# A change to a kernel

A Trainium2 kernel in raw Bass. Each change is traced through the code before it is run; then its result is given, and at the end why.

## The inputs

From the reference program:

~~~python
D_MODEL = 1024
BATCH = 1
SEQ = 512
DEPTH = 1
HEAD_DIM = 64
HEADS_PER_GROUP = D_MODEL // 2 // HEAD_DIM
ATTN_PATTERN = ((128, 1), (512, 4), (2048, 16))
N_ATTN_GROUPS = len(ATTN_PATTERN)
ATTN_WIDTH = HEADS_PER_GROUP * HEAD_DIM
QKV_GROUP_WIDTH = N_ATTN_GROUPS * ATTN_WIDTH
BLK = 128
SSM_WIDTH = D_MODEL // 2
SSM_GROUP = 16
SSM_GROUPS = SSM_WIDTH // SSM_GROUP
SSM_STATE = 64
DT_MIN = 1e-3
DT_MAX = 1e-1
D_FF = ((8 * D_MODEL + 3 * 256 - 1) // (3 * 256)) * 256
EPS = 1e-6
IN_COLS = 3 * QKV_GROUP_WIDTH + SSM_WIDTH + 2 * D_MODEL
SPLIT_POINTS = (QKV_GROUP_WIDTH, 2 * QKV_GROUP_WIDTH, 3 * QKV_GROUP_WIDTH,
                3 * QKV_GROUP_WIDTH + SSM_WIDTH, 3 * QKV_GROUP_WIDTH + SSM_WIDTH + D_MODEL)
kernel_name = "hybrid_gated_dilated_attn_s5_swiglu"
_drawn_inputs = setup_inputs
def setup_inputs(seed: int = 0) -> dict:
    key = jax.random.key(seed)
    ks = jax.random.split(key, 24)
    f32 = jnp.float32
    def normal(k, shape, scale):
        return jax.random.normal(k, shape, f32) * scale
    n_idx = jnp.arange(SSM_STATE, dtype=f32)
    return {
        "x": normal(ks[0], (BATCH, SEQ, D_MODEL), 1.0),
        "g_mix": 1.0 + normal(ks[1], (DEPTH, D_MODEL), 0.02),
        "w_in": normal(ks[2], (DEPTH, D_MODEL, IN_COLS), D_MODEL ** -0.5),
        "g_q": 1.0 + normal(ks[3], (DEPTH, HEAD_DIM), 0.02),
        "g_k": 1.0 + normal(ks[4], (DEPTH, HEAD_DIM), 0.02),
        "w_attn_proj": normal(ks[5], (DEPTH, ATTN_WIDTH, D_MODEL), ATTN_WIDTH ** -0.5),
        "lambda_re": -0.5 + normal(ks[6], (DEPTH, SSM_GROUPS, SSM_STATE), 0.01),
        "lambda_im": math.pi * n_idx + normal(ks[7], (DEPTH, SSM_GROUPS, SSM_STATE), 0.01),
        "log_dt": jax.random.uniform(ks[8], (DEPTH, SSM_GROUPS), f32, math.log(DT_MIN), math.log(DT_MAX)),
        "b_re": normal(ks[9], (DEPTH, SSM_GROUPS, SSM_STATE, SSM_GROUP), (2 * SSM_GROUP) ** -0.5),
        "b_im": normal(ks[10], (DEPTH, SSM_GROUPS, SSM_STATE, SSM_GROUP), (2 * SSM_GROUP) ** -0.5),
        "c_re": normal(ks[11], (DEPTH, SSM_GROUPS, SSM_GROUP, SSM_STATE), (2 * SSM_STATE) ** -0.5),
        "c_im": normal(ks[12], (DEPTH, SSM_GROUPS, SSM_GROUP, SSM_STATE), (2 * SSM_STATE) ** -0.5),
        "d_skip": normal(ks[13], (DEPTH, SSM_WIDTH), 1.0),
        "w_glu_a": normal(ks[14], (DEPTH, SSM_WIDTH, D_MODEL), SSM_WIDTH ** -0.5),
        "w_glu_b": normal(ks[15], (DEPTH, SSM_WIDTH, D_MODEL), SSM_WIDTH ** -0.5),
        "w_out": normal(ks[16], (DEPTH, D_MODEL, D_MODEL), D_MODEL ** -0.5),
        "g_ffn": 1.0 + normal(ks[17], (DEPTH, D_MODEL), 0.02),
        "w_ffn_gate": normal(ks[18], (DEPTH, D_MODEL, D_FF), D_MODEL ** -0.5),
        "w_ffn_up": normal(ks[19], (DEPTH, D_MODEL, D_FF), D_MODEL ** -0.5),
        "w_ffn_down": normal(ks[20], (DEPTH, D_FF, D_MODEL), D_FF ** -0.5),
    }
def setup_inputs(seed=0):
    import zlib
    import numpy as np
    out = dict(_drawn_inputs(seed))
    spreads = {}
    factors = {'g_mix': 8.0,
     'g_q': 8.0,
     'g_k': 8.0,
     'lambda_re': 64.0,
     'lambda_im': 39.088,
     'log_dt': 39.408,
     'b_re': 55.128,
     'b_im': 56.256,
     'c_re': 55.448,
     'c_im': 55.392,
     'g_ffn': 3.942}
    for name, (base, spread) in spreads.items():
        noise = np.random.default_rng([zlib.crc32(name.encode()), seed]).standard_normal(out[name].shape)
        drawn = base * np.exp(spread * noise) if base else spread * noise
        out[name] = __import__('jax').numpy.asarray(drawn.astype(out[name].dtype))
    for name, factor in factors.items():
        out[name] = (out[name] * factor).astype(out[name].dtype)
    return out
~~~

## The kernel

This version passes the check below. Parts that the changes do not touch are left out, as marked.

~~~python
from contextlib import ExitStack
import numpy as np
import concourse.bass as bass
from concourse import mybir
F32 = mybir.dt.float32
F32R = mybir.dt.float32r
ALU = mybir.AluOpType
ACT = mybir.ActivationFunctionType
AX_X = mybir.AxisListType.X
P = 128
SEQ = 512
DM = 1024
TB = SEQ // P
KT = DM // P
HD = 64
NPAIR = 4
# ... lines 17 to 21 left out
NG = 32
NPR = NG // 2
CH = 16
CL = 8
# ... lines 26 to 32 stand in the diff
W_GATE = W_QK + 24
W_MIX = W_GATE + 16
W_OUT = W_MIX + 12
W_FFN = W_OUT + 8
# ... lines 37 to 47 left out
def build(nc, t):
    with ExitStack() as ctx:
        sems = {}
        def sem(name):
            if name not in sems:
                sems[name] = ctx.enter_context(nc.semaphore(name))
            return sems[name]
        def sb(stack, name, shape, dt=F32):
            return stack.enter_context(nc.sbuf_tensor(name, shape, dt))
# ... lines 57 to 62 left out
        ident = sb(ctx, "ident", [P, P])
# ... lines 64 to 74 left out
        def cut(arena, n, at=at):
# ... lines 76 to 101 left out
        uT = x_in_f[:, 0:4 * SEQ].rearrange("p (m x) -> p m x", m=4)
        w1T = x_in_f.rearrange("p (r q x) -> p r q x", r=2, q=NPR)
        aB = aB_f.rearrange("p (r q k c) -> p r q k c", r=2, q=NPR, k=CL)
# ... lines 105 to 113 left out
        turned = [aB_f[:, n * 1024:(n + 1) * 1024] for n in range(4)]
        ygelu = rot_f
        LR, LI, DT, ZR, ANG, KQ, RR, DEN, SQ, RD, MAG, M8, SIN, S2, COS, NR, T1, T2, CR, CI, ER, EI, FR, FI = range(24)
        sv = [states[:, n, :] for n in range(24)]
# ... lines 118 to 123 stand in the diff
        late_stack.close()
        off = lambda a, n: late[:, a:a + n]
        zt = off(0, 3072).rearrange("p (s n c) -> p s n c", s=6, n=TB)
        V_AT, V_STEP = 3072, 12544
        vt = [off(V_AT + b * V_STEP, 1536).rearrange("p (g n c) -> p g n c", g=3, n=TB) for b in range(2)]
        qT = off(4608, 1536).rearrange("p (g t) -> p g t", g=3)
# ... lines 130 to 143 stand in the diff
        xn2 = off(4096, 4096).rearrange("p (n c) -> p n c", n=TB)
        s_raw = off(8192, FT * SEQ).rearrange("p (m t) -> p m t", m=FT)
        sg = off(19456, 1024).rearrange("p (m t) -> p m t", m=2)
        oT = off(20480, 4096).rearrange("p (m t) -> p m t", m=KT)
        y_out = off(4096, 4096).rearrange("p (n c) -> p n c", n=TB)
        ps = ctx.enter_context(nc.psum_tensor("ps", [P, 8, 512], F32))
        z_d = nc.dram_tensor("z_d", (9, SEQ, AW), F32, kind="Internal").ap()
# ... lines 151 to 157 stand in the diff
        act_evac, dve_evac = sem("act_evac"), sem("dve_evac")
        misc_act, misc_dve = sem("misc_act"), sem("misc_dve")
        params_in, dsk_in = sem("params_in"), sem("dsk_in")
        x_loaded = [sem(f"x_loaded{n}") for n in range(TB)]
        first_in = sem("first_in")
        z_root, z_newton = sem("z_root"), sem("z_newton")
        zt_k_in, yT_in = sem("zt_k_in"), sem("yT_in")
        act_tab, dve_tab, pool_tab = sem("act_tab"), sem("dve_tab"), sem("pool_tab")
        sumsq_done, row_r_done, xn_done = sem("sumsq_done"), sem("row_r_done"), sem("xn_done")
        x_turned, hT_hi_done, hT_lo_done = sem("x_turned"), sem("hT_hi_done"), sem("hT_lo_done")
        c_turned = sem("c_turned")
        u_stored, uc_loaded = sem("u_stored"), sem("uc_loaded")
        z_stored, z_sq, z_sum, z_scaled, z_step = sem("z_stored"), sem("z_sq"), sem("z_sum"), sem("z_scaled"), sem("z_step")
        w1_filled, kall_done, kall_out = sem("w1_filled"), sem("kall_done"), sem("kall_out")
        k_stored, toep_in, xst_zeroed = sem("k_stored"), sem("toep_in"), sem("xst_zeroed")
        s_done, scan_step, xst_done, y_done = sem("s_done"), sem("scan_step"), sem("xst_done"), sem("y_done")
        y_stored, yT_hi_done, yT_lo_done = sem("y_stored"), sem("yT_hi_done"), sem("yT_lo_done")
# ... lines 175 to 200 stand in the diff
        AE_GLU, DE_GLU = AE_G + 8, DE_Z + 8
        DE_MIX = DE_GLU + 8
        DE_OUT = DE_MIX + 8
        AE_F, DE_F = AE_GLU + 2 * FB, DE_OUT + 2 * FB
        def wait_apart(eng, *waits):
            values = [eng.to_reg(value) for _, value in waits]
            eng.wait_ge(params_in, PARAMS)
            for (s, _), value in zip(waits, values):
                eng.wait_ge(s, value)
        def store_z(eng, sec, par):
            eng.dma_start(z_d[bass.ds(sec, 1)].rearrange("s (m p) c -> p (s m) c", p=P),
                          zs[:, bass.ds(par, 1)].rearrange("p b m c -> p (b m) c")).then_inc(z_stored, 16)
# ... lines 213 to 215 left out
        def in_cols(cc):
            return lambda j, h: t["w_in"][bass.ds((2 * j + h) * P, P), bass.ds(cc * 512, 512)]
# ... lines 218 to 220 left out
        def _(sp):
            def load(w, j, src, slot=None):
                if not (isinstance(w, int) and w < WRAW):
                    sp.wait_ge(w_lo_done, w - WRAW + 1)
                for h in range(2):
                    sp.dma_start(w_raw[:, j % WRAW, h * 512:(h + 1) * 512], src(j, h)).then_inc(raw_landed[j % WRAW], 16)
            for n in range(TB):
                sp.dma_start(x_in[:, n], t["x"][0, n * P:(n + 1) * P, :]).then_inc(x_loaded[n], 16)
                if n == 0:
                    sp.dma_start(ident[:, :], t["ident"]).then_inc(first_in, 16)
# ... lines 231 to 233 left out
            pin = lambda dst, src: sp.dma_start(dst, src).then_inc(params_in, 16)
# ... lines 235 to 260 left out
            for j in range(CL):
                sp.dma_start(uc[(CL - 1 - j) * CH:(CL - j) * CH], ug[:, :, j, :]).then_inc(uc_loaded, 16)
# ... lines 263 to 280 left out
            def load_rows(sec, dst, i, done):
                src = z_d[sec][:, bass.ds(i * P, P)]
                if sec % 3 == 0:
                    sp.dma_start(dst.rearrange("p (n c) -> p n c", n=TB), src.rearrange("(n p) c -> p n c", p=P)
                                 ).then_inc(done, 16)
                else:
                    v = src.rearrange("(m a b) c -> a m b c", a=4, b=4)
                    for b in range(4):
                        sp.dma_start(dst[:, b * P:(b + 1) * P], v[:, :, b]).then_inc(done, 16)
            def load_pair(i, sections):
                for s in sections:
                    load_rows(s, off(s * 512, 512), i, zt_qk_in if s < 4 else zt_k_in)
            def load_values(i):
                for g in range(3):
                    load_rows(6 + g, late[:, bass.ds((i % 2) * V_STEP + (V_AT + g * 512), 512)], i, zt_v_in)
            sp.wait_ge(z_stored, 16 * 8)
            load_pair(0, range(5))
# ... lines 298 to 312 stand in the diff
            w = W_MIX
            for mat, c in (("b", 0), ("a", 0), ("b", 1), ("a", 1), ("p", 0), ("p", 1)):
                src = t[{"b": "w_glu_b", "a": "w_glu_a", "p": "w_attn_proj"}[mat]]
                for j in range(2):
                    sp.wait_ge(w_lo_done, w - WRAW + 1)
                    for h in range(2):
                        sp.dma_start(w_raw[:, w % WRAW, h * 512:(h + 1) * 512],
                                     cols(src, c)(j, h)).then_inc(raw_landed[w % WRAW], 16)
                    w += 1
            for c in range(2):
# ... lines 323 to 329 stand in the diff
                    sp.wait_ge(w_lo_done, W_FFN - WRAW + 1 + j + 4 * f)
                    for h, name in enumerate(("w_ffn_gate", "w_ffn_up")):
                        sp.dma_start(w_raw[:, j, h * 512:(h + 1) * 512].rearrange("p (k c) -> p k c", k=2),
                                     t[name][2 * j * P:(2 * j + 2) * P, bass.ds(f * 256, 256)]
                                     .rearrange("(k p) c -> p k c", p=P)).then_inc(raw_landed[j], 16)
            def down(w, j, row):
                sp.wait_ge(w_lo_done, w - WRAW + 1)
                for h in range(2):
                    sp.dma_start(w_raw[:, j, h * 512:(h + 1) * 512],
                                 t["w_ffn_down"][bass.ds(row * P, P), h * 512:(h + 1) * 512]).then_inc(raw_landed[j], 16)
            with sp.Fori(0, FT // 4) as q:
# ... lines 341 to 349 left out
        def _(pool):
            n_tab = [0]
            def tab(ins):
                n_tab[0] += 1
                ins.then_inc(pool_tab, 1)
# ... lines 355 to 412 left out
            pool.wait_ge(misc_act, MA_C)
# ... lines 414 to 427 left out
            while n < NC:
                by = lambda a: a.unsqueeze(2).to_broadcast([P, NPR, n])
# ... lines 430 to 435 left out
            tab(pool.tensor_copy(m8row, sv[M8].unsqueeze(2).to_broadcast([P, NPR, NC])))
# ... lines 437 to 443 left out
            kg = k_d.rearrange("g c x -> c g x")
            for j in range(CL):
                n = (j + 1) * CH
# ... lines 447 to 481 stand in the diff
                    g = gate[:, 8 + 4 * c + m]
                    pool.tensor_tensor(g, g, sgb[:, m], ALU.mult).then_inc(glu_done, 1)
            for n in range(TB):
                pool.wait_ge(sumsq_done, 2 * TB + n + 1)
                tt(row_ss[:, n:n + 1], row_ss[:, n:n + 1], row_ss2[:, n:n + 1], ALU.add)
                row_root(n)
        def rounder(act):
            def hi(w, j):
# ... lines 490 to 493 left out
                nc.scalar.activation(w_hi[:, j % WSPL], w_raw[:, j % WRAW], ACT.Copy).then_inc(w_hi_done, 1)
            return hi
        def subtracter(dve):
            def lo(w, j):
                dve.wait_ge(w_hi_done, w + 1)
                nc.vector.tensor_tensor(w_lo[:, j % WSPL], w_raw[:, j % WRAW], w_hi[:, j % WSPL].bitcast(F32),
                                        ALU.subtract).then_inc(w_lo_done, 1)
            return lo
        @block.scalar
        def _(act):
# ... lines 504 to 507 left out
            for n in range(TB):
                act.wait_ge(x_loaded[n], 16)
                nc.scalar.activation(zs[:, n // 2, 2 * (n % 2):2 * (n % 2) + 2].rearrange("p a b -> p (a b)"),
                                     x_in[:, n], ACT.Square, accum_out=row_ss[:, n:n + 1]).then_inc(sumsq_done, 1)
            hi(0, 0)
            def gained(wave, g):
                for k in range(KT):
                    act.wait_ge(x_turned, KT * wave + k + 1)
                    nc.scalar.activation(hT_hi[:, k], ps[:, k], ACT.Copy, scale=g[:, k:k + 1]).then_inc(hT_hi_done, 1)
# ... lines 517 to 523 left out
            nc.scalar.activation(sv[M8], sv[ZR], ACT.Exp, scale=float(CL)).then_inc(act_tab, 1)
# ... lines 525 to 531 left out
            nc.scalar.activation(ctr_f[:, 0:256], ps[:, 4, 0:256], ACT.Copy).then_inc(misc_act, 1)
            nc.scalar.activation(ctr_f[:, 256:512], ps[:, 5, 0:256], ACT.Copy, scale=-1.0).then_inc(misc_act, 1)
            for m in (0, 2):
                act.wait_ge(gemm_steps, 4 * (W_V - 1) + m + 1)
                nc.scalar.activation(uT[:, m].rearrange("p (j c) -> p j c", j=CL),
                                     ps[:, m].rearrange("p (c j) -> p j c", j=CL), ACT.Copy).then_inc(act_evac, 1)
# ... lines 538 to 575 left out
            act.wait_ge(uc_loaded, 16 * CL)
            for f in (0, 2, 4, 6):
                act.wait_ge(w1_filled, f + 1)
                nc.scalar.activation(w1T[:, f // 4, f % 4 * 4:f % 4 * 4 + 4].rearrange("p q x -> p (q x)"),
                                     ps[:, 4 + f % 4], ACT.Copy).then_inc(misc_act, 1)
            act.wait_ge(kall_done, 1)
            nc.scalar.activation(kall_f[:, 0:512], ps[:, 4], ACT.Copy).then_inc(misc_act, 1)
# ... lines 583 to 589 left out
            for b in range(4):
                act.wait_ge(y_done, b + 1)
                nc.scalar.activation(ygelu[:, b * 512:(b + 1) * 512], ps[:, 4 + b], ACT.Gelu_apprx_tanh
                                     ).then_inc(misc_act, 1)
            with act.Fori(0, NPAIR // 2) as i2:
                for b in range(2):
                    i = i2 * 2 + b
                    hi(W_GATE + 1 + 4 * i, 1)
                    for g in range(3):
                        act.wait_ge(qk_turned, 6 * i + g + 1)
                        nc.scalar.activation(qT[:, g], ps[:, 4 + g], ACT.Copy, scale=gqk[:, 2:3]).then_inc(misc_act, 1)
                    for u in range(9):
                        if u < 8:
                            act.wait_ge(misc_dve, MD_S + md_scores(u) + MD_PAIR * i)
                            n, h = u // 2, u % 2
                            if u >= 2:
# ... lines 606 to 616 stand in the diff
                                                 yT_raw[:, bass.ds(i, 1)].rearrange("p m (i c) -> p (m c) i", i=CL),
                                                 ACT.Copy).then_inc(yT_hi_done, 1)
                        if u >= 1:
# ... lines 620 to 628 stand in the diff
                        evac(gate[:, bass.ds(i * 4 + m, 1)].rearrange("p b c -> p (b c)"), m, W_GATE + 3 + 4 * i, ACT.Sigmoid)
            w = W_MIX
            for c in range(2):
                hi(w + 1, w + 1)
                if c:
                    act.wait_ge(cmb_dve, 3)
# ... lines 635 to 640 stand in the diff
                hi(w + 3, w + 3)
# ... lines 642 to 649 stand in the diff
                for m in range(4):
                    act.wait_ge(mix_done, 4 * c + m + 1)
                    nc.scalar.activation(hT_hi[:, 4 * c + m], gate[:, 4 * c + m], ACT.Copy).then_inc(mix_hi_done, 1)
                w += 2
            def half_squares(c, sums):
                for n in range(TB):
                    act.wait_ge(dve_evac, DE_MIX + 4 * c + n + 1)
                    at = slice(c * 512, (c + 1) * 512)
                    nc.scalar.activation(xn2[:, n, at], x1[:, n, at], ACT.Square, accum_out=sums[:, n:n + 1]
# ... lines 659 to 672 left out
            def mid_hi(row, j, q):
                act.wait_ge(gemm_steps, 4 * (W_DOWN + j - 1) + 4 * q if isinstance(q, int) else 4 * (W_DOWN + j - 1) + 4 * q)
                nc.scalar.activation(yT_hi[:, j % 2], s_raw[:, bass.ds(row, 1)].rearrange("p b c -> p (b c)"),
                                     ACT.Copy).then_inc(s_hi_done, 1)
# ... lines 677 to 686 left out
        def _(dve):
            lo = subtracter(dve)
            V = nc.vector
            n_tab = [0]
            def tab(ins):
                n_tab[0] += 1
                ins.then_inc(dve_tab, 1)
# ... lines 694 to 793 left out
            def scan(ins, sync=True):
                n_scan[0] += 1
                ins.then_inc(scan_step, 1)
# ... lines 797 to 805 left out
            def to_states(r, half_step, op):
                for h in range(2):
                    rows = slice(64 * h, 64 * h + 64)
                    ins = V.tensor_tensor(xst[rows, r, :, h, 1:NC], cut_c(turned[r])[rows], cut_c(tmp)[rows], op)
                    if r == 0 or h == 0:
                        half_step(ins)
                    else:
                        ins.then_inc(xst_done, 1)
# ... lines 814 to 820 left out
            def turn_im():
                scan(V.tensor_tensor(zi, s_im, r_re, ALU.mult), False)
                V.tensor_tensor(tmp, s_re, r_im, ALU.mult).then_inc(misc_dve, 1)
                dve.wait_ge(misc_dve, MD_S)
                dve.wait_ge(scan_step, n_scan[0])
                scan(V.tensor_tensor(zi, zi, tmp, ALU.subtract))
            def scan_re():
                scan(V.tensor_tensor_scan(yr, m8row_f, zr, 0.0, ALU.mult, ALU.add))
            def scan_im():
                scan(V.tensor_tensor_scan(yi, m8row_f, zi, 0.0, ALU.mult, ALU.add))
            def back_re():
# ... lines 832 to 834 left out
                to_states(0, scan, ALU.subtract)
            def back_im():
                scan(V.tensor_tensor(cut_c(zi), cut_c(yi), cut_c(r_re), ALU.mult), False)
                scan(V.tensor_tensor(cut_c(tmp), cut_c(yr), cut_c(r_im), ALU.mult))
                to_states(1, scan, ALU.add)
            z_chunk(3, also=(turn_re, turn_im))
            z_chunk(4, also=(scan_re, scan_im))
# ... lines 842 to 852 stand in the diff
                    lo(W_GATE + 1 + 4 * i, 1)
                    for g in range(3):
# ... lines 855 to 871 stand in the diff
                            V.tensor_tensor(yT_lo[:, bass.ds(i, 1)].rearrange("p m (c i) -> p (m c) i", i=CL),
# ... lines 873 to 881 stand in the diff
            def step(ins, sync=True):
                n_cmb[0] += 1
# ... lines 884 to 893 stand in the diff
                dve.wait_ge(cmb_act, 1)
                for s in range(2):
                    step(V.tensor_tensor(cmb[:, 3, s], cmb[:, 1, s], stat(s, 1), ALU.mult), s == 1)
# ... lines 897 to 921 stand in the diff
                    dve.wait_ge(act_evac, AE_G + 4 * c + m + 1)
                    V.tensor_tensor(sgb[:, m], sgb[:, m], ps[:, m], ALU.mult).then_inc(dve_evac, 1)
                w += 4
            for c in range(2):
                lo(w + 1, w + 1)
                lo(w + 2, w + 2)
                for m in range(4):
# ... lines 929 to 933 left out
                    V.tensor_tensor(ga, ga, gate[:, 8 + 4 * c + m], ALU.add).then_inc(mix_done, 1)
                for m in range(4):
                    dve.wait_ge(mix_hi_done, 4 * c + m + 1)
                    V.tensor_tensor(hT_lo[:, 4 * c + m], gate[:, 4 * c + m], hT_hi[:, 4 * c + m].bitcast(F32),
                                    ALU.subtract).then_inc(mix_lo_done, 1)
# ... lines 939 to 943 left out
            for c in range(2):
                for j in range(1, 5):
                    lo(W_OUT + 4 * c + j, j)
                for n in range(TB):
                    dve.wait_ge(gemm_steps, 4 * (W_OUT + 4 * c + 3) + n + 1)
                    xh = x1[:, n, c * 512:(c + 1) * 512]
                    V.tensor_tensor(xh, xh, ps[:, n], ALU.add).then_inc(dve_evac, 1)
# ... lines 951 to 965 left out
            def mid_lo(row, j):
                dve.wait_ge(s_hi_done, row + 1)
                V.tensor_tensor(yT_lo[:, j % 2], s_raw[:, bass.ds(row, 1)].rearrange("p b c -> p (b c)"),
                                yT_hi[:, j % 2].bitcast(F32), ALU.subtract).then_inc(s_lo_done, 1)
# ... lines 970 to 977 left out
            for m in range(2 * TB):
                dve.wait_ge(down_done, m + 1)
                at = slice(m % 2 * 512, (m % 2 + 1) * 512)
                V.tensor_tensor(y_out[:, m // 2, at], x1[:, m // 2, at], ps[:, m], ALU.add).then_inc(out_done, 1)
        @block.tensor
        def _(pe):
            T = nc.tensor
            def products(w, j, first, last, operands, bank_free, ready=None):
                for m in range(4):
# ... lines 987 to 992 left out
                    for h in range(2):
                        for k, (a, b) in enumerate(((0, 0), (1, 0), (0, 1))):
                            lhsT, rhs = operands(m, h, (w_hi, w_lo)[b][:, j % WSPL, h * 512:(h + 1) * 512], a)
                            ins = T.matmul(ps[:, m], lhsT, rhs, start=first and h == 0 and k == 0,
# ... lines 997 to 1022 left out
            def rows_turned(wave, src):
                for n in range(TB):
                    pe.wait_ge(xn_done, TB * wave + n + 1)
                    for k in range(KT):
                        ins = T.transpose(ps[:, k, n * P:(n + 1) * P], src[:, n, k * P:(k + 1) * P], ident[:, :])
# ... lines 1028 to 1035 left out
            for r in range(2):
                for h in range(2):
                    ins = T.transpose(ps[:, 4 + r, h * P:(h + 1) * P], cnat[:, r, h], ident[:, :])
# ... lines 1039 to 1047 left out
            pe.wait_ge(misc_act, MA_C)
            for f in range(8):
                if f >= 4:
                    pe.wait_ge(misc_act if f % 2 == 0 else misc_dve, (MA_C if f % 2 == 0 else 0) + (f - 4) // 2 + 1)
                for x in range(4):
                    ins = T.transpose(ps[:, 4 + f % 4, x * P:(x + 1) * P],
                                      aB[:, f // 4, f % 4 * 4 + x].rearrange("p k c -> p (k c)"), ident[:, :])
                ins.then_inc(w1_filled, 1)
            pe.wait_ge(misc_act, MA_C + 3)
            for q in range(NPR):
                for r in range(2):
                    ins = T.matmul(ps[32 * (q % 4):32 * (q % 4) + 32, 4, q // 4 * P:(q // 4 + 1) * P],
                                   bb2[:, r, q].rearrange("p h c -> p (h c)"),
                                   ca[:, r, q, 0:CL].rearrange("p k c -> p (k c)"), start=r == 0, stop=r == 1)
            ins.then_inc(kall_done, 1)
            with pe.Fori(0, 3) as c:
                run(columns(W_QK + 4 * c, 4, by_token, h_acts, alternating(AE_U + 4 + 2 * c, DE_U + 4 + 2 * c)))
            pe.wait_ge(uc_loaded, 16 * CL)
            pe.wait_ge(misc_act, MA_K)
            pe.wait_ge(misc_dve, MD_W1)
            for r in range(2):
                for q in range(NPR):
                    for h in range(2):
                        ins = T.matmul(ps[64 * h:64 * h + 64, 4 + 2 * r + q // 8, q % 8 * NC:(q % 8 + 1) * NC],
                                       w1T[:, r, q, 64 * h:64 * h + 64], uc[:, 2 * q + h], start=True, stop=True)
            ins.then_inc(s_done, 1)
# ... lines 1074 to 1076 left out
            pe.wait_ge(toep_in, 16 * CL)
            for q in range(NPR):
# ... lines 1079 to 1082 left out
                for h in range(2):
                    ins = T.matmul(out[:, h * NC:(h + 1) * NC], toep[:, 2 * q + h], uc[:, 2 * q + h], start=False,
                                   stop=True, skip_group_check=True)
                if q % 4 == 3:
                    ins.then_inc(y_done, 1)
            def scores(i, n):
                heads = (slice(0, 64), slice(64, 128))
                k0 = 0 if n else P
                q = slice(n * P, (n + 1) * P)
                for h in range(2):
                    if n:
                        pe.wait_ge(misc_dve, MD_S + md_scores(2 * n - 2 + h) + MD_PAIR * i)
                    T.matmul(ps[:, 4 + h, k0:256], qT[heads[h], 0, q], kT[heads[h], 0, n * P - P + k0:n * P + P],
                             start=True, stop=True)
                for g in (1, 2):
                    for h in range(2):
                        ins = T.matmul(ps[:, 4 + h, (g + 1) * P:(g + 2) * P], qT[heads[h], g, q], kT[heads[h], g, q],
                                       start=True, stop=True)
                        if g == 2:
                            ins.then_inc(scores_done, 1)
            def turn_prob(i, u):
                pe.wait_ge(prob_done, 8 * i + u + 1)
                if u:
                    pe.wait_ge(misc_act, MA_Y + ma_probT(u - 1) + MA_PAIR * i)
# ... lines 1107 to 1126 stand in the diff
                    i = i2 * 2 + b
                    pe.wait_ge(zt_qk_in, 16 * 10 * i + 16 * 10)
                    pe.wait_ge(misc_dve, MD_S + md_scores(7) - MD_PAIR + MD_PAIR * i)
                    def gate_bank_free(m):
# ... lines 1131 to 1134 left out
                    for s in range(6):
                        if s < 3:
                            pe.wait_ge(misc_act, MA_Y + (-3, -2, 0)[s] + MA_PAIR * i)
                        if s == 3:
                            pe.wait_ge(misc_dve, MD_S + MD_PAIR * i)
# ... lines 1140 to 1143 left out
                        if s >= 4:
                            pe.wait_ge(misc_act, MA_Y + s - 3 + MA_PAIR * i)
                        for n in range(TB):
                            ins = T.transpose(ps[:, 4 + s % 4, n * P:(n + 1) * P], zt[:, s, n], ident[:, :])
                        ins.then_inc(qk_turned, 1)
                    next(gates)
                    pe.wait_ge(misc_act, MA_Y + 3 + MA_PAIR * i)
                    pe.wait_ge(misc_dve, MD_S + 3 + MD_PAIR * i)
                    for u in range(10):
                        if u < 8 and u % 2 == 0:
                            scores(i, u // 2)
                        for _ in range((1, 1, 1, 2, 1, 1, 2, 1, 0, 1)[u]):
# ... lines 1156 to 1163 stand in the diff
                return lambda m: pe.wait_ge(dve_evac, d0 + m + 1)
            pe.wait_ge(yT_lo_done, 4)
            w = W_MIX
            run(columns(w, 2, by_feature, y_acts, by_act(AE_G - 4)))
            run(columns(w + 2, 2, by_feature, y_acts, by_act(AE_G)))
            run(columns(w + 4, 2, by_feature, y_acts, by_dve(DE_Z)))
# ... lines 1170 to 1184 stand in the diff
                run(columns(W_OUT + 4 * c, 4, by_token, h_acts, by_dve(DE_GLU + 4 + 4 * c), split_rows(mix_lo_done, 0)))
            pe.wait_ge(dve_evac, DE_OUT)
            rows_turned(1, xn2)
            with pe.Fori(0, FB) as f:
                for j in range(4):
                    w = W_FFN + j + 4 * f
                    pe.wait_ge(w_lo_done, w + 1)
                    for m in range(4):
# ... lines 1193 to 1198 left out
                        for h in range(2):
                            for k, (a, b) in enumerate(((0, 0), (1, 0), (0, 1))):
                                at_w = m // 2 * 512 + h * 256 + m % 2 * P
                                ins = T.matmul(ps[:, m], (w_hi, w_lo)[b][:, j % WSPL, at_w:at_w + P],
                                               h_acts[a][:, 2 * j + h, :], start=j == 0 and h == 0 and k == 0,
                                               stop=j == 3 and h == 1 and k == 2)
                        ins.then_inc(gemm_steps, 1)
            def down(w, j, row, first, last):
                pe.wait_ge(w_lo_done, w + 1)
                pe.wait_ge(s_lo_done, row + 1)
                for m in ((4, 5, 6, 7, 0, 1, 2, 3) if first else range(2 * TB)):
# ... lines 1210 to 1213 left out
                    for k, (a, b) in enumerate(((0, 0), (1, 0), (0, 1))):
                        ins = T.matmul(ps[:, m], y_acts[a][:, j % 2, n * P:(n + 1) * P],
                                       (w_hi, w_lo)[b][:, j % WSPL, h * 512:(h + 1) * 512], start=first and k == 0, stop=last and k == 2,
                                       skip_group_check=not (first or last))
                    if last:
                        ins.then_inc(down_done, 1)
                    elif m % 2:
                        ins.then_inc(gemm_steps, 1)
# ... lines 1222 to 1249 left out
~~~

## The check

Each version is built for the chip and then run in the instruction-level simulator with its race detector on. The run must end, and the outputs must be finite and agree with the reference within bounds. A version can fail by a data race, a semaphore race, a deadlock, NaN or inf, wrong values, a read of memory that it has not written, or a refusal by the build. The simulator fills memory that was never written with NaN and refuses most reads of bytes that still belong to an earlier tile.

## Change 1, to the kernel above

~~~diff
--- before.py
+++ after.py
@@ -26,7 +26,6 @@
 NC = SEQ // CL
 WRAW = 4
 WSPL = 2
-OW = HD + 2
 W_U = 0
 W_V = W_U + 4
 W_QK = W_V + 12
@@ -118,6 +117,9 @@
         late_stack = ExitStack()
         yT_hi = sb(late_stack, "yT_hi", [P, 4, SEQ], F32R)
         yT_lo = sb(late_stack, "yT_lo", [P, 4, SEQ], F32R)
+        attn_stack = ExitStack()
+        o_sum = sb(attn_stack, "o_sum", [P, NPAIR * 2, SEQ])
+        attn_stack.close()
         aT_hi = sb(late_stack, "aT_hi", [P, 4, SEQ], F32R)
         aT_lo = sb(late_stack, "aT_lo", [P, 4, SEQ], F32R)
         late = sb(late_stack, "late", [P, 26624])
@@ -130,14 +132,15 @@
         kT = off(6144, 1536).rearrange("p (g t) -> p g t", g=3)
         negs = off(7680, 1024).rearrange("p (b k) -> p b k", b=2)
         prob = off(8704, 1024).rearrange("p (b k) -> p b k", b=2)
-        probT = off(9728, 1024).rearrange("p (b k) -> p b k", b=2)
-        ost = [off(a, 1056).rearrange("p (s n h e) -> p s n h e", s=2, n=TB, h=2) for a in (10752, 25344)]
+        probT = off(9728, 2048).rearrange("p (b k) -> p b k", b=4)
+        ost = [off(25344 + 32 * b, 32).rearrange("p (s n h e) -> p s n h e", s=2, n=TB, h=2) for b in range(2)]
+        stats = off(25408, 128).rearrange("p (s n c) -> p s n c", s=2, n=TB)
+        stats_nat = off(25536, 64).rearrange("p (n c) -> p n c", n=TB)
         yT_raw = off(11808, 2048).rearrange("p (m x) -> p m x", m=4)
         gate = off(17152, 8192).rearrange("p (m t) -> p m t", m=16)
-        oall = off(0, 4224).rearrange("p (s n g e) -> p s n g e", s=2, n=TB, g=8)
-        oall_d = off(0, 4224).rearrange("p (s n i x) -> p s n i x", s=2, n=TB, i=NPAIR)
-        a_tok = off(4608, 2048).rearrange("p (n g e) -> p n g e", n=TB, g=8)
-        a_tmp = off(7680, 2048).rearrange("p (n g e) -> p n g e", n=TB, g=8)
+        a_raw = off(0, 2048).rearrange("p (m t) -> p m t", m=4)
+        a_tmp = off(2048, 2048).rearrange("p (m t) -> p m t", m=4)
+        shares = off(4096, 4096).rearrange("p (s n c) -> p s n c", s=2, n=TB)
         cmb = off(9728, 5 * 2 * 32).rearrange("p (x s n g) -> p x s n g", x=5, s=2, n=TB)
         sgb = off(13856, 2048).rearrange("p (m t) -> p m t", m=4)
         x1 = off(0, 4096).rearrange("p (n c) -> p n c", n=TB)
@@ -151,7 +154,7 @@
         u_d = nc.dram_tensor("u_d", (NG * CH, CL, NC), F32, kind="Internal").ap()
         k_d = nc.dram_tensor("k_d", (NG, CH, CL * CH), F32, kind="Internal").ap()
         y_d = nc.dram_tensor("y_d", (NG * CH, CL, NC), F32, kind="Internal").ap()
-        o_d = nc.dram_tensor("o_d", (2, NPAIR, SEQ, 2 * OW), F32, kind="Internal").ap()
+        o_d = nc.dram_tensor("o_d", (SEQ, 4 * NPAIR), F32, kind="Internal").ap()
         raw_landed = [sem(f"raw_landed{s}") for s in range(WRAW)]
         w_hi_done, w_lo_done = sem("w_hi_done"), sem("w_lo_done")
         gemm_steps = sem("gemm_steps")
@@ -175,26 +178,26 @@
         zt_qk_in, zt_v_in = sem("zt_qk_in"), sem("zt_v_in")
         qk_turned, scores_done, prob_done, prob_turned, o_done = (
             sem("qk_turned"), sem("scores_done"), sem("prob_done"), sem("prob_turned"), sem("o_done"))
-        o_stored, oall_in = [sem(f"o_stored{b}") for b in range(2)], sem("oall_in")
-        cmb_dve, cmb_act, a_ready, a_turned, aT_hi_done, aT_lo_done = (
-            sem("cmb_dve"), sem("cmb_act"), sem("a_ready"), sem("a_turned"), sem("aT_hi_done"), sem("aT_lo_done"))
+        stats_done, stats_out, stats_in = sem("stats_done"), sem("stats_out"), sem("stats_in")
+        cmb_dve, cmb_act, shares_done, shares_wide, shares_spread, spread_used, a_done, aT_hi_done, aT_lo_done = (
+            sem("cmb_dve"), sem("cmb_act"), sem("shares_done"), sem("shares_wide"), sem("shares_spread"), sem("spread_used"), sem("a_done"),
+            sem("aT_hi_done"), sem("aT_lo_done"))
         glu_done, mix_mul, mix_done, mix_hi_done, mix_lo_done = (
             sem("glu_done"), sem("mix_mul"), sem("mix_done"), sem("mix_hi_done"), sem("mix_lo_done"))
         x1_in = sem("x1_in")
         s_raw_done, s_hi_done, s_lo_done = sem("mid_done"), sem("mid_hi_done"), sem("mid_lo_done")
         down_done, down_evac, out_turned, out_done, out_stored = (
             sem("down_done"), sem("down_evac"), sem("out_turned"), sem("out_done"), sem("out_stored"))
-        O_FREE = 16
         MA_C, MA_W1, MA_K, MA_Y = 2, 6, 7, 11
         MD_W1, MD_S = 4, 5
-        MA_PAIR, MD_PAIR = 11, 19
+        MA_PAIR, MD_PAIR = 11, 15
         MA_ATT, MD_ATT = MA_Y + NPAIR * MA_PAIR, MD_S + NPAIR * MD_PAIR
         def ma_probT(u):
             return 3 + u + 1
         def md_scores(u):
-            return 3 + u + 1 + max(0, u - 2)
-        def md_out(u):
-            return 3 + min(8, u + 3) + u + 1
+            return 3 + u + 1 + max(0, (u - 2) // 2)
+        def md_out(n):
+            return 3 + min(8, 2 * n + 4) + n + 1
         AE_U, DE_U = 2, 2
         AE_Z, DE_Z = AE_U + 18, DE_U + 18
         AE_G = AE_Z + 16
@@ -298,15 +301,13 @@
             sp.wait_ge(z_stored, 16 * 9)
             load_pair(0, (5,))
             load_values(0)
-            sp.wait_ge(y_stored, 16 * (CL - 2))
-            for b in range(2):
-                sp.wait_ge(o_stored[b], O_FREE)
+            sp.wait_ge(y_stored, 16 * CL)
             with sp.Fori(1, NPAIR) as i:
                 load(W_GATE + 4 * i, 0, in_cols(i + 10))
                 sp.wait_ge(qk_turned, 6 * i)
                 load_pair(i, range(6))
                 load(W_GATE + 4 * i + 1, 1, in_cols(i + 10))
-                sp.wait_ge(o_done, 8 * i - 7)
+                sp.wait_ge(o_done, 4 * i - 3)
                 load_values(i)
                 for j in range(2, 4):
                     load(W_GATE + 4 * i + j, j, in_cols(i + 10))
@@ -323,7 +324,7 @@
                 for j in range(4):
                     load(W_OUT + 4 * c + j, j, cols(t["w_out"], c))
                 if c == 0:
-                    sp.wait_ge(a_ready, 1)
+                    sp.wait_ge(aT_lo_done, 4)
                     sp.dma_start(x1, t["x"].rearrange("b (n p) c -> p (b n) c", p=P)).then_inc(x1_in, 16)
             with sp.Fori(0, FB) as f:
                 for j in range(4):
@@ -447,35 +448,21 @@
                 pool.dma_start(toep[j * CH:(j + 1) * CH, :, CL * CH - n:CL * CH], kg[:, :, 0:n]).then_inc(toep_in, 16)
             pool.wait_ge(s_done, 1)
             pool.memset(xst, 0.0).then_inc(xst_zeroed, 1)
-            def store_o(i, b):
-                dst = o_d[0][bass.ds(i, 1)].rearrange("i (n p) x -> p (i n) x", p=P)
-                pool.dma_start(dst, ost[b][:, 0].rearrange("p n h e -> p n (h e)")).then_inc(o_stored[b], 16)
-                dst = o_d[1][bass.ds(i, 1)].rearrange("i (m a b) x -> (i a) m b x", a=4, b=4)
-                src = ost[b][:, 1].rearrange("p n h e -> p n (h e)")
-                for c in range(4):
-                    pool.dma_start(dst[:, :, c], src[:, c]).then_inc(o_stored[b], 16)
             pool.wait_ge(misc_act, MA_Y)
             for i in range(CL):
                 pool.dma_start(y_d.rearrange("(q h c) i k -> i c q h k", q=NPR, h=2)[i],
                                rot_f.rearrange("p (q h c) -> p q h c", q=NPR, h=2)[i * CH:(i + 1) * CH]
-                               ).then_inc(o_stored[i] if i < 2 else y_stored, 16)
-            for b in range(2):
-                pool.wait_ge(o_stored[b], O_FREE)
-            pool.wait_ge(y_stored, 16 * (CL - 2))
+                               ).then_inc(y_stored, 16)
+            pool.wait_ge(y_stored, 16 * CL)
             for b in range(2):
                 pool.dma_start(yT_raw[:, 2 * b:2 * b + 2], y_d.rearrange("(m p) i k -> p m (i k)", p=P)[:, 2 * b:2 * b + 2]
                                ).then_inc(yT_in, 16)
-            with pool.Fori(0, NPAIR // 2) as i2:
-                for b in range(2):
-                    i = i2 * 2 + b
-                    pool.wait_ge(misc_dve, MD_S + MD_PAIR + MD_PAIR * i)
-                    store_o(i, b)
-            for b in range(2):
-                pool.wait_ge(o_stored[b], O_FREE + 80 * NPAIR // 2)
-            for s in range(2):
-                for n in range(TB):
-                    pool.dma_start(oall_d[:, s, n], o_d[s][:, n * P:(n + 1) * P, :].rearrange("i p x -> p i x")
-                                   ).then_inc(oall_in, 16)
+            pool.wait_ge(stats_done, NPAIR)
+            by_class = o_d.rearrange("(m a b) c -> a m b c", a=4, b=4)
+            for n in range(TB):
+                pool.dma_start(by_class[:, :, n], stats[:, 1, n]).then_inc(stats_out, 16)
+            pool.wait_ge(stats_out, 16 * TB)
+            pool.dma_start(stats_nat, o_d.rearrange("(n p) c -> p n c", p=P)).then_inc(stats_in, 16)
             for c in range(2):
                 for m in range(4):
                     pool.wait_ge(dve_evac, DE_Z + 4 * c + m + 1)
@@ -606,11 +593,11 @@
                                 act.wait_ge(prob_turned, 8 * i + u - 1)
                             k0 = 0 if n else P
                             nc.scalar.activation(prob[:, u % 2, k0:256], negs[:, u % 2, k0:256], ACT.Exp, scale=-1.0,
-                                                 bias=ost[b][:, 0, n, h, HD:HD + 1],
-                                                 accum_out=ost[b][:, 0, n, h, HD + 1:HD + 2])
+                                                 bias=ost[b][:, 0, n, h, 0:1],
+                                                 accum_out=ost[b][:, 0, n, h, 1:2])
                             nc.scalar.activation(prob[:, u % 2, 256:512], negs[:, u % 2, 256:512], ACT.Exp, scale=-1.0,
-                                                 bias=ost[b][:, 1, n, h, HD:HD + 1],
-                                                 accum_out=ost[b][:, 1, n, h, HD + 1:HD + 2]).then_inc(prob_done, 1)
+                                                 bias=ost[b][:, 1, n, h, 0:1],
+                                                 accum_out=ost[b][:, 1, n, h, 1:2]).then_inc(prob_done, 1)
                         if u == 5:
                             act.wait_ge(yT_in, 32)
                             nc.scalar.activation(yT_hi[:, bass.ds(i, 1)].rearrange("p m (c i) -> p (m c) i", i=CL),
@@ -620,9 +607,9 @@
                             v = u - 1
                             k0 = 0 if v // 2 else P
                             act.wait_ge(prob_turned, 8 * i + v + 1)
-                            if v >= 2:
-                                act.wait_ge(o_done, 8 * i + v - 1)
-                            nc.scalar.activation(probT[:, v % 2, k0:512], ps[:, 6, k0:512], ACT.Copy).then_inc(misc_act, 1)
+                            if v >= 4:
+                                act.wait_ge(o_done, 4 * i + v // 2 - 1)
+                            nc.scalar.activation(probT[:, v % 4, k0:512], ps[:, 6, k0:512], ACT.Copy).then_inc(misc_act, 1)
                         if u in (1, 4, 7):
                             hi(W_GATE + u // 3 + 2 + 4 * i, u // 3 + 2)
                     for m in range(4):
@@ -635,6 +622,11 @@
                     nc.scalar.activation(cmb[:, 1], cmb[:, 0], ACT.Exp).then_inc(cmb_act, 1)
                 hi(w + 2, w + 2)
                 if c:
+                    act.wait_ge(shares_done, 1)
+                    for k in range(2):
+                        nc.scalar.activation(shares[:, k].rearrange("p n (g e) -> p (n g) e", e=HD),
+                                             cmb[:, 4, k].rearrange("p n g -> p (n g)").unsqueeze(2).to_broadcast([P, 32, HD]),
+                                             ACT.Copy).then_inc(shares_wide, 1)
                     act.wait_ge(glu_done, 4)
                 for m in range(4):
                     evac(sgb[:, m], m, w + 1, ACT.Sigmoid)
@@ -642,8 +634,8 @@
                 hi(w + 4, w + 4)
                 w += 4
             for k in range(4):
-                act.wait_ge(a_turned, k + 1)
-                nc.scalar.activation(aT_hi[:, k], ps[:, 4 + k], ACT.Copy).then_inc(aT_hi_done, 1)
+                act.wait_ge(a_done, 4)
+                nc.scalar.activation(aT_hi[:, k], a_raw[:, k], ACT.Copy).then_inc(aT_hi_done, 1)
             for c in range(2):
                 hi(w + 1, w + 1)
                 hi(w + 2, w + 2)
@@ -842,11 +834,10 @@
             z_chunk(5, also=(back_re, back_im))
             z_sums(5)
             z_scale(5)
-            def add_o(u, b):
-                n, h = u // 2, u % 2
-                return V.tensor_copy(ost[b][:, :, n, h, 0:HD],
-                                     ps[:, 7, (u % 4) * P:(u % 4 + 1) * P].rearrange("p (s e) -> p s e", s=2)
-                                     ).then_inc(misc_dve, 1)
+            def add_o(i, n):
+                V.tensor_copy(o_sum[:, bass.ds(2 * i, 1), n * P:(n + 1) * P].rearrange("p b t -> p (b t)"), ps[:, 7, 0:P])
+                V.tensor_copy(o_sum[:, bass.ds(2 * i + 1, 1)].rearrange("p o (x y b) -> p (o b) y x", y=4, b=4)[:, n],
+                              ps[:, 7, P:2 * P].rearrange("p (y x) -> p y x", y=4)).then_inc(misc_dve, 1)
             with dve.Fori(0, NPAIR // 2) as i2:
                 for b in range(2):
                     i = i2 * 2 + b
@@ -855,17 +846,15 @@
                         dve.wait_ge(qk_turned, 6 * i + g + 4)
                         V.tensor_copy(kT[:, g], ps[:, 4 + (3 + g) % 4]).then_inc(misc_dve, 1)
                     for u in range(10):
-                        if u == 0:
-                            dve.wait_ge(o_stored[b], 80 * i2 + O_FREE)
                         if u < 8:
                             n, h = u // 2, u % 2
                             wait_apart(dve, (scores_done, 8 * i + u + 1),
                                        *([(prob_done, 8 * i + u - 1)] if u >= 2 else []))
                             k0 = 0 if n else P
                             V.tensor_tensor_reduce(negs[:, u % 2, k0:256], ps[:, 4 + u % 2, k0:256], masks[:, k0:256],
-                                                   -1.0, 3.0e38, ALU.add, ALU.min, ost[b][:, 0, n, h, HD:HD + 1])
+                                                   -1.0, 3.0e38, ALU.add, ALU.min, ost[b][:, 0, n, h, 0:1])
                             V.tensor_tensor_reduce(negs[:, u % 2, 256:512], ps[:, 4 + u % 2, 256:512], masks[:, 256:512],
-                                                   -1.0, 3.0e38, ALU.add, ALU.min, ost[b][:, 1, n, h, HD:HD + 1]
+                                                   -1.0, 3.0e38, ALU.add, ALU.min, ost[b][:, 1, n, h, 0:1]
                                                    ).then_inc(misc_dve, 1)
                         if u == 6:
                             wait_apart(dve, (yT_hi_done, i + 1))
@@ -873,9 +862,13 @@
                                             yT_raw[:, bass.ds(i, 1)].rearrange("p m (i c) -> p (m c) i", i=CL),
                                             yT_hi[:, bass.ds(i, 1)].bitcast(F32).rearrange("p m (c i) -> p (m c) i", i=CL),
                                             ALU.subtract).then_inc(yT_lo_done, 1)
-                        if u >= 2:
-                            dve.wait_ge(o_done, 8 * i + u - 1)
-                            add_o(u - 2, b)
+                        if u >= 3 and u % 2:
+                            n = (u - 3) // 2
+                            dve.wait_ge(o_done, 4 * i + n + 1)
+                            add_o(i, n)
+                        if u == 9:
+                            V.tensor_copy(stats.rearrange("p s n c -> p (s n) c")[:, :, bass.ds(4 * i, 4)],
+                                          ost[b].rearrange("p s n h e -> p (s n) (h e)")).then_inc(stats_done, 1)
                         if u in (1, 4, 7):
                             lo(W_GATE + u // 3 + 2 + 4 * i, u // 3 + 2)
             n_cmb = [0]
@@ -884,10 +877,9 @@
                 ins.then_inc(cmb_dve, 1)
                 if sync:
                     dve.wait_ge(cmb_dve, n_cmb[0])
-            stat = lambda s, e: oall[:, s, :, :, HD + e]
-            wide = lambda a: a.unsqueeze(3).to_broadcast([P, TB, 8, HD])
+            stat = lambda s, e: (stats_nat, stats[:, 0])[1 - s].rearrange("p n (g e) -> p n g e", e=2)[:, :, :, e]
             def combine():
-                dve.wait_ge(oall_in, 128)
+                dve.wait_ge(stats_in, 16)
                 step(V.tensor_tensor(cmb[:, 2, 0], stat(0, 0), stat(1, 0), ALU.min))
                 for s in range(2):
                     step(V.tensor_tensor(cmb[:, 0, s], cmb[:, 2, 0], stat(s, 0), ALU.subtract), s == 1)
@@ -897,25 +889,31 @@
                 step(V.tensor_tensor(cmb[:, 2, 0], cmb[:, 3, 0], cmb[:, 3, 1], ALU.add))
                 step(V.reciprocal(cmb[:, 2, 1], cmb[:, 2, 0]))
                 for s in range(2):
-                    step(V.tensor_tensor(cmb[:, 4, s], cmb[:, 1, s], cmb[:, 2, 1], ALU.mult), s == 1)
-            def combined():
-                step(V.tensor_tensor(a_tok, oall[:, 0, :, :, 0:HD], wide(cmb[:, 4, 0]), ALU.mult), False)
-                step(V.tensor_tensor(a_tmp, oall[:, 1, :, :, 0:HD], wide(cmb[:, 4, 1]), ALU.mult))
-                V.tensor_tensor(a_tok, a_tok, a_tmp, ALU.add).then_inc(a_ready, 1)
+                    ins = V.tensor_tensor(cmb[:, 4, s], cmb[:, 1, s], cmb[:, 2, 1], ALU.mult)
+                ins.then_inc(shares_done, 1)
+            def combined(i):
+                dve.wait_ge(shares_spread, 2 * i + 2)
+                V.tensor_tensor(a_raw[:, i], o_sum[:, 2 * i], ps[:, 4 + 2 * (i % 2)], ALU.mult)
+                V.tensor_tensor(a_tmp[:, i], o_sum[:, 2 * i + 1], ps[:, 5 + 2 * (i % 2)], ALU.mult).then_inc(spread_used, 1)
+                dve.wait_ge(spread_used, i + 1)
+                V.tensor_tensor(a_raw[:, i], a_raw[:, i], a_tmp[:, i], ALU.add).then_inc(a_done, 1)
             w = W_MIX
             for c in range(2):
                 lo(w + 1, w + 1)
                 if c:
                     combine()
                 lo(w + 2, w + 2)
+                lo(w + 3, w + 3)
                 if c:
-                    combined()
-                lo(w + 3, w + 3)
+                    for i in range(2):
+                        combined(i)
                 lo(w + 4, w + 4)
                 if c:
+                    for i in range(2, NPAIR):
+                        combined(i)
                     for k in range(4):
                         dve.wait_ge(aT_hi_done, k + 1)
-                        V.tensor_tensor(aT_lo[:, k], ps[:, 4 + k], aT_hi[:, k].bitcast(F32), ALU.subtract
+                        V.tensor_tensor(aT_lo[:, k], a_raw[:, k], aT_hi[:, k].bitcast(F32), ALU.subtract
                                         ).then_inc(aT_lo_done, 1)
                 for m in range(4):
                     dve.wait_ge(gemm_steps, 4 * (w + 3) + m + 1)
@@ -1107,20 +1105,19 @@
                 for x in range(0 if u // 2 else 1, 4):
                     ins = T.transpose(ps[:, 6, x * P:(x + 1) * P], prob[:, u % 2, x * P:(x + 1) * P], ident[:, :])
                 ins.then_inc(prob_turned, 1)
-            def values(i, u, b):
-                n, h = u // 2, u % 2
-                pe.wait_ge(misc_act, MA_Y + ma_probT(u) + MA_PAIR * i)
-                if u == 0:
+            def values(i, n, b):
+                pe.wait_ge(misc_act, MA_Y + ma_probT(2 * n + 1) + MA_PAIR * i)
+                if n == 0:
                     pe.wait_ge(zt_v_in, 16 * 9 * i + 16 * 9)
-                if u:
-                    pe.wait_ge(misc_dve, MD_S + md_out(u - 1) + MD_PAIR * i)
-                e = slice(h * HD, (h + 1) * HD)
+                else:
+                    pe.wait_ge(misc_dve, MD_S + md_out(n - 1) + MD_PAIR * i)
                 terms = ([(0, 0, n - 1)] if n else []) + [(0, 1, n), (1, 2, n), (1, 3, n)]
-                for x, (s, blk, key) in enumerate(terms):
+                for s, blk, key in terms:
                     g = (0, 0, 1, 2)[blk]
-                    ins = T.matmul(ps[:, 7, (u % 4) * P + s * HD:(u % 4) * P + (s + 1) * HD],
-                                   probT[:, u % 2, blk * P:(blk + 1) * P], vt[b][:, g, key, e],
-                                   start=blk in ((0 if n else 1), 2), stop=blk in (1, 3))
+                    for h in range(2):
+                        ins = T.matmul(ps[h * HD:(h + 1) * HD, 7, s * P:(s + 1) * P], vt[b][:, g, key, h * HD:(h + 1) * HD],
+                                       probT[:, (2 * n + h) % 4, blk * P:(blk + 1) * P],
+                                       start=blk in ((0 if n else 1), 2), stop=blk in (1, 3))
                 ins.then_inc(o_done, 1)
             with pe.Fori(0, NPAIR // 2) as i2:
                 for b in range(2):
@@ -1156,8 +1153,8 @@
                             next(gates)
                         if 1 <= u < 9:
                             turn_prob(i, u - 1)
-                        if u >= 2:
-                            values(i, u - 2, b)
+                        if u >= 3 and u % 2:
+                            values(i, (u - 3) // 2, b)
             def by_act(a0):
                 return lambda m: pe.wait_ge(act_evac, a0 + m + 1)
             def by_dve(d0):
@@ -1170,15 +1167,22 @@
             glu = columns(w + 6, 2, by_feature, y_acts, by_act(AE_G + 4))
             for _ in range(4):
                 next(glu)
-            pe.wait_ge(a_ready, 1)
+            def spread(i):
+                if i >= 2:
+                    pe.wait_ge(spread_used, i - 1)
+                for s in range(2):
+                    for n in range(TB):
+                        ins = T.transpose(ps[:, 4 + 2 * (i % 2) + s, n * P:(n + 1) * P],
+                                          shares[:, s, n, i * P:(i + 1) * P], ident[:, :])
+                    ins.then_inc(shares_spread, 1)
+            pe.wait_ge(shares_wide, 2)
             pe.wait_ge(misc_act, MA_ATT)
             pe.wait_ge(misc_dve, MD_ATT)
-            for k in range(4):
-                for n in range(TB):
-                    ins = T.transpose(ps[:, 4 + k, n * P:(n + 1) * P],
-                                      a_tok[:, n, 2 * k:2 * k + 2].rearrange("p g e -> p (g e)"), ident[:, :])
-                ins.then_inc(a_turned, 1)
+            for i in range(2):
+                spread(i)
             run(glu)
+            for i in range(2, NPAIR):
+                spread(i)
             for c in range(2):
                 run(columns(w + 8 + 2 * c, 2, by_feature, a_acts, by_dve(DE_Z + 4 + 4 * c), split_rows(aT_lo_done, 0)))
             for c in range(2):
~~~

### Trace

1. The diff in order.
   - `OW` goes. `o_sum` [128, 8, 512] is allocated and freed before `aT_hi` and `aT_lo`, so it shares their bytes.
   - `probT` has four slots. `ost` shrinks to 32 floats a buffer, and `stats`, `stats_nat`, `a_raw`, `a_tmp` and `shares` take offsets in `late`.
   - `o_d` becomes (512, 16). Semaphores change; `MD_PAIR` is 15, with new `md_scores` and `md_out`.
   - SP waits change (`y_stored`, `o_done`, `aT_lo_done`). Pool drops `store_o` and the `oall` loads, and moves only statistics.
   - ACT: new bias and accumulator targets, `probT` slot waits, widening of shares, `aT_hi` from `a_raw`.
   - DVE: `add_o` into `o_sum`, `stats` copy, `combine`, `combined(i)`.
   - PE: `values` per block with transposed output, `spread(i)` in banks 4..7.

2. Overlay: `o_sum` is 8*512*4 = 16384 bytes; `aT_hi` and `aT_lo` are 8192 each, an exact cover. Could ACT overwrite `o_sum` while it is read? ACT copies after `act.wait_ge(a_done, 4)`. The fourth increment comes from the add in `combined(3)`, issued after `dve.wait_ge(spread_used, i + 1)` with value 4, which follows both `o_sum` reads. `aT_lo` over `o_sum[4..7]` is written later still, after `aT_hi_done`. Closed.

3. Offsets. `probT` is 9728..11776, below `yT_raw` at 11808. `ost` 25344..25408, `stats` ..25536 and `stats_nat` ..25600 lie past `gate` (ends 25344) and below 26624. `a_raw` and `a_tmp` 0..4096 and `shares` 4096..8192 cover zt, vt[0], qT, kT and part of negs. `combine` waits `stats_in`, which follows `stats_done` 4, which follows `o_done` 16, so attention readers are finished. `cmb` at 9728 overlays `probT` under the same chain.

4. Counts on `misc_dve`: 3 kT copies + 8 scores + 4 outputs = 15. Outputs fall at u=3,5,7,9. For u=0 `md_scores` is 4; u=3 gives 7; u=4 gives 8+1 = 9; u=7 gives 11+2 = 13. `md_out(0)` = 3+4+1 = 8, `md_out(3)` = 3+8+4 = 15. All match the issue order. Only the second copy in `add_o` increments; VectorE is strict FIFO, as the Trainium skill's PSUM page says of its queue, and the one increment follows both copies.

5. Can the attention loop lock? PE u=3: `turn_prob(2)` needs prob_done 3, then `values(0)` needs probT(1), made by ACT at u=2. DVE u=3 handles score 3, then waits `o_done` 1, which PE supplies. PE u=4 needs scores 2 and 3 consumed: done. ACT v=4 reuses slot 0 and waits `o_done` 4i+1, supplied at PE u=3. Last, PE u=9 runs `values(3)` after probT(7). For the next pair, v=0 has no own wait, but exp(0) waits a DVE score that follows `o_done` 4i+4. No cycle.

6. Matmul legality and flags. Output `ps[h*64:(h+1)*64, 7, s*128:(s+1)*128]`, lhsT [128,64], rhs [128,128]: legal. Does h=1 starting inside h=0's group clear it? The Trainium skill's PSUM page says a start clears the bank in the written quadrants only. h=0 uses quadrants 0-1 and h=1 quadrants 2-3. Within one quadrant s=0 finishes blk 1 before blk 2 starts. For n=0, blk 1 alone starts and stops. The sums survive.

7. Bank 7 between engines: `values(n)` waits `md_out(n-1)`; next pair's s=3 transpose waits `MD_S + MD_PAIR * i`, past output 3. `values(0)` comes after the wait for all three kT copies. Banks are kept apart.

8. Dilated indices. `load_rows` places token 16m+4a+b at partition 32a+m, block b. `add_o` reads (y x) with y=a, x=m and writes `(x y b)` at b=n, token 16x+4y+n. Correct. The merge `(o b)` has o of size 1, the same kind as `p m (i c) -> p (m c) i`. Statistics: `by_class[:, :, n]` has shape [4,32,16] with token 16m+4a+n, and the reload gives natural tokens. `stat(0)` picks `stats[:,0]`, `stat(1)` picks `stats_nat`; column 4i+2h+e equals (g e).

9. `stats` copy at u=9: ACT's last accumulator write (unit 7) precedes prob_done 8i+8, hence `turn_prob(7)`, `values(3)` and `o_done` 4i+4, which DVE has awaited. DVE's rewrite of `ost[b]` two pairs later is behind its `scores_done` wait, which PE raises after waiting for that pair's kT copies, issued after the `stats` copy; ACT's is behind DVE's score increments. Pool waits 64 on `stats_out` before the DRAM readback, and that is the full total.

10. Combination. `combine` makes 3 steps before ACT's `cmb_dve` 3, so the exp matches. `shares_done` follows both share multiplies. ACT widens (n g) by 64; transposing columns i*128..+128 puts group 2i+h on partitions 64h+e, matching `o_sum[:, 2i]`. Each multiply reads one PSUM input. The add waits for the second multiply, and the first completed ahead of it in FIFO.

11. Late-phase order: DVE runs lo(w+2), lo(w+3), then combined(0,1). PE does the first `glu` steps, spread(0,1), the rest of `glu`, then spread(2) after `spread_used` 1 and spread(3) after 2. ACT widens before the sigmoid that frees banks, depending only on DVE's `combine`. `lo(w+4)` follows combined(1), so PE gets `spread_used` without it. SP's `aT_lo_done` 4 wait comes after W_OUT loads whose w_lo_done 3 back lies beyond the aT work, so no needed load is behind it. The x1 load over `a_raw` is after its last read.

12. Removed waits: DVE's `o_stored` wait protected `ost` from Pool's store; no DMA reads `ost` now. SP and Pool both wait the full 128 on `y_stored`. `vt` reuse: i=3 waits `o_done` 9, one step into pair 2, so pair 1 is done.

13. One question stays. `o_sum` and `ost[0]` are now written in pair 0, possibly before the y stores have finished reading `rot_f`. The lines that allocate `rot_f` are left out, so no overlap can be shown. PE's y matmuls themselves precede attention on PE.

14. Forecast: counts, layout and waits agree. The riskiest new access is ACT's write of `aT_hi` over `o_sum`, closed by `act.wait_ge(a_done, 4)`. The remaining risk is a race on early tensors beneath `o_sum` or the new `ost`, which the printed lines do not establish. A pass is expected.

Verdict before the run: it passes the check (chance of passing: 70 in 100).

### Result

The version passed the check. It also gave the right result on a Trainium2 chip.

## Why change 1 passed

A near version deadlocked:

~~~text
DeadlockException: Deadlock detected!
simulate(): machine quiescent with 68 timeline(s) still parked — deadlock:
  core 0 I-1185: parked on SemWait { wait: SyncWait { sync_type: semaphore, id: 108, ant_name: Some("dve_evac"), wait_mode: sem_ge_imm, wait_value: Some(25), wait_reg: None }, receive_overhead_ns: 35 }
  core 0 I-1984: parked on SemWait { wait: SyncWait { sync_type: semaphore, id: 168, ant_name: Some("a_done"), wait_mode: sem_ge_imm, wait_value: Some(4), wait_reg: None }, receive_overhead_ns: 8 }
[cut]
~~~

From that version to this one:

~~~diff
--- before.py
+++ after.py
@@ -904,10 +904,12 @@
                     combine()
                 lo(w + 2, w + 2)
+                lo(w + 3, w + 3)
                 if c:
-                    for i in range(NPAIR):
+                    for i in range(2):
                         combined(i)
-                lo(w + 3, w + 3)
                 lo(w + 4, w + 4)
                 if c:
+                    for i in range(2, NPAIR):
+                        combined(i)
                     for k in range(4):
                         dve.wait_ge(aT_hi_done, k + 1)
~~~

The fragile place is the mix phase with `c` = 1, where DVE's `w` is `W_MIX` + 4. PE holds `glu = columns(w + 6, 2, ...)` with its `w` at `W_MIX`, takes four steps, calls `spread(0)` and `spread(1)`, then `run(glu)`, and only then `spread(2)` and `spread(3)`. The rest of `glu` uses weight `W_MIX` + 7, whose low half is DVE's `lo(w + 3)`. Here that line stands ahead of `combined(0)`, so `run(glu)` can end and `spread(2)` can raise `shares_spread` to 6 for `combined(2)`. PE does not need `lo(w + 4)` before `spread(3)`.

The near version ran `combined(0)` to `combined(3)` before `lo(w + 3)`. `combined(2)` waits for `shares_spread` 6, PE reaches `spread(2)` only after `run(glu)`, and `run(glu)` needs `lo(w + 3)`, queued behind `combined(2)`. That is a cycle. The message fits: `a_done` 4 is ACT's `act.wait_ge(a_done, 4)`, with `combined(3)` never reached, and `dve_evac` 25 is `DE_Z` + 4 + 1 (20 + 5), likely Pool's wait for the first `c` = 1 product. The message does not name the DVE and PE waits of the cycle, and the lines of `products` ahead of its matmuls, where its waits would stand, are left out; its printed matmuls do read `w_lo`. The rule comes from the code: each engine takes its waits in program order.

The trace in hindsight. The forecast was right. Step 11 decided it, by setting DVE's order `lo(w+3)` then `combined(0,1)` against PE's order. It did not say that the rest of `glu` needs the low half of `W_MIX` + 7, the dependency the near version broke, and argued only about `lo(w+4)`. Step 13 rested on left-out lines, the placement of `rot_f`. The passing run shows that the race detector reported nothing there, which settles that doubt for the check; the chip run gave the right result but does not prove an ordering.

To carry over. When work that waits on PE is inserted into DVE's weight-splitting sequence, list for each inserted wait the PE steps ahead of its increment, and check that every weight half those steps use is produced before the wait on DVE.
